# A change to a kernel

A Trainium2 kernel in raw Bass. Each change is traced through the code before it is run; then its result is given, and at the end why.

## The inputs

From the reference program:

~~~python
D_MODEL = 1024
BATCH = 1
SEQ = 1024
DEPTH = 1
CHUNK = 64
PLE_DIM = 256
EPS = 1e-6
LRU_WIDTH = D_MODEL // 2
LRU_BLOCKS = 8
LRU_BLOCK = LRU_WIDTH // LRU_BLOCKS
CONV_WIDTH = 4
LRU_C = 8.0
N_Q_HEADS = 8
N_KV_HEADS = 2
HEAD_DIM = 64
Q_GROUP = N_Q_HEADS // N_KV_HEADS
WINDOW = 128
WINDOW_CHUNKS = WINDOW // CHUNK
ATTN_WIDTH = N_Q_HEADS * HEAD_DIM
KV_WIDTH = N_KV_HEADS * HEAD_DIM
MIX_WIDTH = LRU_WIDTH + ATTN_WIDTH
IN_WIDTH = 2 * LRU_WIDTH + ATTN_WIDTH + 2 * KV_WIDTH
D_FF = 4 * D_MODEL
NEG_INF = -1e30
kernel_name = "hymba_rglru_swa_sink_alibi_block"
_drawn_inputs = setup_inputs
def setup_inputs(seed: int = 0) -> dict:
    key = jax.random.key(seed)
    ks = jax.random.split(key, 24)
    f32 = jnp.float32
    def nrm(k, shape, scale):
        return jax.random.normal(k, shape, f32) * scale
    def gain(k, shape):
        return 1.0 + 0.05 * jax.random.normal(k, shape, f32)
    a0 = jax.random.uniform(ks[10], (DEPTH, LRU_WIDTH), f32, 0.9, 0.999)
    base = a0 ** (1.0 / LRU_C)
    lam = jnp.log(base) - jnp.log1p(-base)
    return {
        "x": nrm(ks[0], (BATCH, SEQ, D_MODEL), 1.0),
        "p": nrm(ks[1], (DEPTH, BATCH, SEQ, PLE_DIM), 1.0),
        "g_mix": gain(ks[2], (DEPTH, D_MODEL)),
        "w_in": nrm(ks[3], (DEPTH, D_MODEL, IN_WIDTH), D_MODEL ** -0.5),
        "w_conv": nrm(ks[4], (DEPTH, CONV_WIDTH, LRU_WIDTH), CONV_WIDTH ** -0.5),
        "b_conv": nrm(ks[5], (DEPTH, LRU_WIDTH), 0.02),
        "w_lru_a": nrm(ks[6], (DEPTH, LRU_BLOCKS, LRU_BLOCK, LRU_BLOCK), LRU_BLOCK ** -0.5),
        "b_lru_a": nrm(ks[7], (DEPTH, LRU_WIDTH), 0.02),
        "w_lru_i": nrm(ks[8], (DEPTH, LRU_BLOCKS, LRU_BLOCK, LRU_BLOCK), LRU_BLOCK ** -0.5),
        "b_lru_i": nrm(ks[9], (DEPTH, LRU_WIDTH), 0.02),
        "lru_lambda": lam,
        "sinks": nrm(ks[11], (DEPTH, N_Q_HEADS), 0.5),
        "g_lru_out": gain(ks[12], (DEPTH, LRU_WIDTH)),
        "g_attn_out": gain(ks[13], (DEPTH, ATTN_WIDTH)),
        "w_out": nrm(ks[14], (DEPTH, MIX_WIDTH, D_MODEL), MIX_WIDTH ** -0.5),
        "g_ffn": gain(ks[15], (DEPTH, D_MODEL)),
        "w_ff1": nrm(ks[16], (DEPTH, D_MODEL, D_FF), D_MODEL ** -0.5),
        "w_ff2": nrm(ks[17], (DEPTH, D_FF, D_MODEL), D_FF ** -0.5),
        "g_ple": gain(ks[18], (DEPTH, D_MODEL)),
        "w_ple_gate": nrm(ks[19], (DEPTH, D_MODEL, D_MODEL), D_MODEL ** -0.5),
        "w_ple_proj": nrm(ks[20], (DEPTH, PLE_DIM, D_MODEL), PLE_DIM ** -0.5),
        "g_final": gain(ks[21], (D_MODEL,)),
    }
def setup_inputs(seed=0):
    import zlib
    import numpy as np
    out = dict(_drawn_inputs(seed))
    spreads = {}
    factors = {'b_lru_a': 21.369, 'b_lru_i': 8.0, 'g_ple': 25.929}
    for name, (base, spread) in spreads.items():
        noise = np.random.default_rng([zlib.crc32(name.encode()), seed]).standard_normal(out[name].shape)
        drawn = base * np.exp(spread * noise) if base else spread * noise
        out[name] = __import__('jax').numpy.asarray(drawn.astype(out[name].dtype))
    for name, factor in factors.items():
        out[name] = (out[name] * factor).astype(out[name].dtype)
    return out
~~~

## The kernel

This version passes the check below. Parts that the changes do not touch are left out, as marked.

~~~python
from contextlib import ExitStack
import numpy as np
import concourse.bass as bass
from concourse import mybir
F32 = mybir.dt.float32
F32R = mybir.dt.float32r
ALU = mybir.AluOpType
ACT = mybir.ActivationFunctionType
AX = mybir.AxisListType
P = 128
SEQ = 1024
D = 1024
KD = D // P
HALF = SEQ // 2
# ... lines 15 to 37 left out
PARTS = ((0, HALF), (HALF, HALF // 2), (HALF + HALF // 2, HALF // 2))
LAST = len(PARTS) - 1
# ... lines 40 to 52 left out
H_MIX, H_LRU, H_ATT, H_PLE = 0, 16, 24, 32
# ... lines 54 to 57 left out
GATE_TOKENS = (PARTS[0], (HALF, HALF), PARTS[1], PARTS[2])
# ... lines 59 to 63 left out
POOL_OUT, DVE_OUT = (6, 7), range(6)
LAST_HALVES = PARTS[LAST][1] // P
# ... lines 66 to 76 left out
def build(nc, x, p, vectors, gates_w, w_in, w_out, w_ff1, w_ff2, w_ple_gate, w_ple_proj, alibi, out):
    ctx = ExitStack()
    with ctx:
# ... lines 80 to 85 left out
        XT, HH, HL, WH, WL, ST = 0, 32 * KB, 64 * KB, 96 * KB, 112 * KB, 128 * KB
        T, Y, G, Q = 144 * KB, 160 * KB, 176 * KB, 192 * KB
        KV = 208 * KB
        xT = at("xT", XT, [P, KD, SEQ])
        h_hi = at("h_hi", HH, [P, KD, SEQ], F32R)
# ... lines 91 to 122 left out
        t_hi = {1: at("t1_hi", G + 8 * KB, [P, LT, HALF], F32R), 2: at("t2_hi", T, [P, LT, HALF], F32R),
                3: h_hi[:, 0:LT, 0:HALF], 4: at("t4_hi", Q + 8 * KB, [P, LT, HALF], F32R)}
# ... lines 125 to 136 left out
        r_fin = at("r_fin", KV, [P, SEQ])
# ... lines 138 to 145 left out
        for name, shape in (("r_mix", [P, SEQ]), ("ident", [P, P]), ("ones", [P, P]), ("vec", [P, NVEC]),
# ... lines 147 to 153 left out
        r_mix, ident, ones, vec = (small[n] for n in ("r_mix", "ident", "ones", "vec"))
# ... lines 155 to 158 left out
        (v_mix, v_conv, v_bconv, v_ba, v_bi, v_lam, v_lru, v_att, v_ffn, v_ple, v_fin, sink) = (
            vec[:, VEC[n]] for n in VEC)
        c_tanh, c_exp = lam[:, 4, :], lam[:, 5, :]
        bank = [ctx.enter_context(nc.psum_tensor(f"bank{i}", [P, HALF], F32)) for i in range(8)]
        x_in = [sem(f"x_in{i}") for i in range(8)]
        stage_in = [sem(f"stage_in{i}") for i in range(STAGES)]
        vec_in, gatew_in, bias_in, p_in = sem("vec_in"), sem("gatew_in"), sem("bias_in"), sem("p_in")
        pw_in, pw_high, pw_ready, pp_kept = sem("pw_in"), sem("pw_high"), sem("pw_ready"), sem("pp_kept")
        last_square = sem("last_square")
        first_w_in, first_x_in, third_x_in, last_done = (
            sem(n) for n in ("first_w_in", "first_x_in", "third_x_in", "last_done"))
        first_high, first_low = sem("first_high"), sem("first_low")
        out_ready = [sem(f"out_ready{k}") for k in range(KD)]
# ... lines 172 to 178 left out
        w_high, h_high, sq_done, rms_done, lam_exp, gates_sig, lru_tanh, lru_exp, lru_root = (
            sem(n) for n in ("w_high", "h_high", "sq_done", "rms_done", "lam_exp", "gates_sig", "lru_tanh",
# ... lines 181 to 199 left out
        fin_diagonal, fin_spread, fin_kept = (sem(n) for n in ("fin_diagonal", "fin_spread", "fin_kept"))
# ... lines 201 to 203 left out
        def half(hf):
            return slice(hf * HALF, (hf + 1) * HALF)
# ... lines 206 to 258 left out
        def gate_block(i, n):
            m = n ^ i
            return slice(m * HD, (m + 1) * HD)
        def place(s):
            return (s % 2, s // 2) if s < 4 else (s // 2, s % 2)
        def piece_free(eng, n):
            if n < 2:
                eng.wait_ge(main_done, 6 + 2 * n)
            elif n < IN_PIECES:
                eng.wait_ge(main_done, 4 * (n + 1))
            elif n < IN_PIECES + 2:
                eng.wait_ge(main_done, L0 + 8 * (n - IN_PIECES + 1))
            else:
                eng.wait_ge(main_done, A0 + 12 + 4 * (n - IN_PIECES - 2))
        def tokens(part):
            return slice(PARTS[part][0], sum(PARTS[part]))
        def span(n):
            return (half(n % 2), HALF) if n < SS_FIN else (tokens(n - SS_FIN), PARTS[n - SS_FIN][1])
        def ring_tile(ring, q):
            return ring[:, q % RING, :] if q < SQ_BY[SS_FIN] else ring[:, q % RING, 0:PARTS[LAST][1]]
        def result(k, part):
            return xT[:, k, tokens(part)]
        def cell(q):
            m, t = CELLS[q]
# ... lines 283 to 292 stand in the diff
            first = tokens(LAST).start + c * P
            return r_fin[:, first:first + P]
        def cell_square(q):
            return sq2[:, (SQ_BY[SS_FIN - 1] + q) % RING, 0:cell(q)[3]]
        def add_square(eng, n, i, ring, total):
            q = SQ_BY[n] - SQ_TILES[n] + i
            if n >= 2 and i == 0:
                eng.wait_ge(ss_done, n - 1)
            eng.wait_ge(sq_done, q + 1)
            if q >= 1:
                eng.wait_ge(sq_used, q)
            dst, src = total[:, span(n)[0]], ring_tile(ring, q)
            if i == 0:
                eng.tensor_copy(dst, src).then_inc(sq_used, 1)
            else:
                eng.tensor_tensor(dst, dst, src, ALU.add).then_inc(sq_used, 1)
        block = ctx.enter_context(nc.Block())
        @block.sync
        def _(sp):
            def load_x(i):
                hf, k = i // 4, 2 * (i % 4)
                sp.dma_start(xT[:, k:k + 2, half(hf)], x.rearrange("(k p) t -> p k t", p=P)[:, k:k + 2, half(hf)]
                             ).then_inc(x_in[i], 16)
            def load_half(s, src):
                if s >= STAGES:
                    sp.wait_ge(w_split, s - STAGES + 1)
                sp.dma_start(stage[:, s % STAGES, :], src).then_inc(stage_in[s % STAGES], 16)
            def load_piece(n, w, i):
# ... lines 321 to 327 stand in the diff
                    x_in[1] if k == 2 else third_x_in, 16)
            for s in range(1, 4):
                if s > 1:
                    load_x(s)
                load_half(s, w_in[place(s)])
            for i in range(4, 8):
                load_x(i)
            for n in range(2, IN_PIECES):
                load_piece(n, w_in, n)
                if n == 2:
                    sp.dma_start(gate_w[:, :, :, :], gates_w).then_inc(gatew_in, 16)
            load_piece(IN_PIECES, w_out, 0)
            sp.wait_ge(y_normed, LT)
            sp.dma_start(bias[:, :], alibi).then_inc(bias_in, 16)
            for i in range(1, OUT_PIECES):
                load_piece(IN_PIECES + i, w_out, i)
            load_piece(FF_FIRST, w_ff1, 0)
            load_piece(FF_FIRST + 1, w_ff2, 0)
            def load_w1(b):
                for h in range(2):
                    sp.dma_start(w_raw[:, FF_FIRST % 2, h * HP:(h + 1) * HP], w_ff1[b, h]).then_inc(w1_in, 16)
            def load_w2(b):
                sp.wait_ge(ff2_done, 16 * b)
                for h in range(2):
                    sp.dma_start(w_raw[:, (FF_FIRST + 1) % 2, h * HP:(h + 1) * HP], w_ff2[b, h]).then_inc(w2_in, 16)
            sp.wait_ge(ff1_done, 4)
            load_w1(1)
            load_w2(1)
            with sp.Fori(2, FF_BLOCKS) as b:
                sp.wait_ge(prod_done, PRODUCTS * b - PRODUCTS)
                load_w1(b)
                load_w2(b)
            sp.wait_ge(prod_done, PRODUCTS * (FF_BLOCKS - 2) + 3)
            sp.dma_start(pT[:, :, :], p.rearrange("(k q) t -> q k t", q=P)).then_inc(p_in, 16)
            for h in range(2):
                sp.dma_start(pw_raw[:, h * HP:(h + 1) * HP], w_ple_proj[0, h]).then_inc(pw_in, 16)
            sp.wait_ge(prod_done, PRODUCTS * (FF_BLOCKS - 2) + 5)
            for i in range(GATE_PIECES):
                load_half(2 * (GATE_FIRST + i), w_ple_gate[i, 0])
                if i == 0:
                    sp.wait_ge(u_scaled, 4 * (FF_BLOCKS - 1))
                load_half(2 * (GATE_FIRST + i) + 1, w_ple_gate[i, 1])
            out_tiles = out.rearrange("(k p) t -> p k t", p=P)
            for part in range(LAST):
                for pair in range(KD // 2):
                    k = 2 * pair
                    sp.wait_ge(out_ready[k], part + 1)
                    sp.wait_ge(out_ready[k + 1], part + 1)
                    sp.dma_start(out_tiles[:, k:k + 2, tokens(part)], result(slice(k, k + 2), part)
                                 ).then_inc(out_done[pair], 16)
            for run in SP_STORES:
                for k in range(run.start, run.stop):
                    sp.wait_ge(out_ready[k], LAST + 1)
                sp.dma_start(out_tiles[:, run, tokens(LAST)], result(run, LAST)).then_inc(last_done, 16)
            for pair in range(KD // 2):
                sp.wait_ge(out_done[pair], 16 * LAST)
            sp.wait_ge(last_done, 16 * (len(SP_STORES) + len(ACT_STORES)))
        @block.gpsimd
        def _(pool):
            pool.memset(ident[:, :], 0.0).then_inc(pool_chain, 1)
            pool.memset(ones[:, :], 1.0).then_inc(consts, 1)
# ... lines 389 to 401 left out
            def probs(u):
                pool.wait_ge(den_done, u + 1)
                e = prob[:, u % 2, :].rearrange("p (b k) -> p b k", k=P)
                pool.tensor_tensor(e, e, den[:, u % 2, :].unsqueeze(2).to_broadcast([P, 8, P]),
                                   ALU.mult).then_inc(p_ready, 1)
# ... lines 407 to 461 left out
                w2_low(b)
                w1_low(b + 1)
            w2_low(FF_BLOCKS - 1)
            sums(SS_PLE, sq2, acc2)
            low(2 * GATE_FIRST)
            low(2 * GATE_FIRST + 1)
            total_rest(pool, SS_PLE)
            low(2 * (GATE_FIRST + 1))
            low(2 * (GATE_FIRST + 1) + 1)
            sums(SS_PLE + 1, sq2, acc2)
            total_rest(pool, SS_PLE + 1)
            def final_add(q):
                m, t, tok, _ = cell(q)
                if m == 0:
                    pool.wait_ge(ss_done, SS_PLE + t + 1)
                pool.wait_ge(sq_done, SQ_BY[SS_FIN - 1] + q + 1)
                pool.wait_ge(sq_used, SQ_BY[SS_FIN - 1] + q)
                dst = acc2[:, tok]
                if m == 0:
                    pool.tensor_copy(dst, cell_square(q)).then_inc(sq_used, 1)
                else:
                    pool.tensor_tensor(dst, dst, cell_square(q), ALU.add).then_inc(sq_used, 1)
            for q in range(len(CELLS) - 2):
                final_add(q)
# ... lines 486 to 491 stand in the diff
        def _(pe):
            def passes(o, whi, wlo, hh, hl, first, last, onto=False):
                pe.matmul(o, whi, hh, start=first, stop=False, skip_group_check=onto)
                pe.matmul(o, whi, hl, start=False, stop=False, skip_group_check=onto)
                return pe.matmul(o, wlo, hh, start=False, stop=last, skip_group_check=onto)
            def group(g, n, kt, m, hf, k_h, h_first, ready, middle=None):
                cols = PIECE // kt
                o, before = main_bank(g)
                o = o[:, :]
                if before is not None:
                    pe.wait_ge(main_free, before + 1)
                for k in range(kt):
                    if ready and k == 0:
                        pe.wait_ge(w_split, 2 * n + 1)
                    if ready and k == kt // 2:
                        pe.wait_ge(w_split, 2 * n + 2)
                    if h_first is not None:
                        pe.wait_ge(h_ready, h_first + k + 1)
                    if middle is not None and k == kt // 2:
                        middle()
                    c = k * cols + m * P
                    sl = [w[:, n % 2, c:c + P] for w in (w_hi, w_lo)]
                    hh, hl = h_hi[:, k_h + k, half(hf)], h_lo[:, k_h + k, half(hf)]
                    last = passes(o, sl[0], sl[1], hh, hl, k == 0, k == kt - 1)
                last.then_inc(main_done, 1)
            def first_half():
                pe.wait_ge(first_high, 1)
                pe.wait_ge(h_high, H_MIX + 1)
                for m in range(2):
                    pe.matmul(bank[m][:, :], w_hi[:, 0, m * P:(m + 1) * P], h_hi[:, 0, half(0)], start=True,
                              stop=False)
                pe.wait_ge(first_low, 1)
                for m in range(2):
                    pe.matmul(bank[m][:, :], w_lo[:, 0, m * P:(m + 1) * P], h_hi[:, 0, half(0)], start=False,
                              stop=False)
                pe.wait_ge(h_ready, H_MIX + 1)
# ... lines 528 to 530 left out
                for s in range(4):
# ... lines 532 to 534 left out
                    for k in range(4 * h + (s == 0), 4 * h + 4):
                        if s == 0 and k == 2:
                            pe.wait_ge(w_split, 1)
                        if n == 0:
                            pe.wait_ge(h_ready, H_MIX + k + 1)
                        for m in range(2):
                            c = k * 256 + m * P
                            last = passes(bank[2 * n + m][:, :], w_hi[:, n, c:c + P], w_lo[:, n, c:c + P],
                                          h_hi[:, k, half(0)], h_lo[:, k, half(0)], k == 0, k == KD - 1)
                            if k == KD - 1:
                                last.then_inc(main_done, 1)
            def sum_rows(n, total, b):
                if n >= 1:
                    pe.wait_ge(rms_done, n)
                tok, width = span(n)
                if n in SPLIT_SUMS:
# ... lines 551 to 553 left out
                    pe.matmul(bank[b][:, 0:width], ones_r[:, :], hi, start=True, stop=False)
                    pe.matmul(bank[b][:, 0:width], ones_r[:, :], lo, start=False, stop=True).then_inc(ss_done, 1)
                else:
                    pe.wait_ge(sq_used, SQ_BY[n])
                    pe.matmul(bank[b][:, 0:width], ones[:, :], total[:, tok], start=True, stop=True
# ... lines 559 to 628 left out
            for _ in range(WARM):
                pe.matmul(bank[7][:, 0:P], ones[:, :], ones[:, :], start=True, stop=True)
            pe.wait_ge(consts, 3)
            first_half()
            for g in range(4, IN_GROUPS):
# ... lines 634 to 643 left out
                group(g, n, KD, m, hf, 0, H_MIX + KD if g == 4 else None, g >= 8 and g % 4 == 0, middle)
# ... lines 645 to 673 left out
            def product(b, i):
# ... lines 675 to 683 left out
                hh, hl = right(i, h_hi, t_hi), right(i, h_lo, t_lo)
# ... lines 685 to 689 left out
                for hf in range(2):
                    pe.wait_ge(u_ready, 4 * b + (2 * hf + 2 + RING_FREE))
                    for m in range(KD):
                        q = KD * hf + m
                        o = bank[4 + q % 4][:, :]
                        pe.wait_ge(y_added, 16 * b + (q + 1))
                        for k in range(2):
                            c = k * D + m * P
                            hh, hl = u_hi[:, k, half(hf)], u_lo[:, k, half(hf)]
                            last = passes(o, w_hi[:, n2, c:c + P], w_lo[:, n2, c:c + P], hh, hl, k == 0, k == 1)
                        last.then_inc(ff2_done, 1)
            pe.sem_inc(relu_done, 4)
            pe.sem_inc(y_added, 4)
            pe.wait_ge(rms_done, SS_ATT + 2)
            pe.wait_ge(w_split, 2 * (FF_FIRST + 1))
            for hf in range(2):
                for m in range(2):
                    pe.wait_ge(relu_done, 2 * hf + m + 1)
                pe.wait_ge(main_free, A0 + (14, 16)[hf])
                for k, m in [(k, m) for k in range(KD) for m in range(2)]:
                    if m == 0:
                        pe.wait_ge(ffn_ready, KD * hf + k + 1)
                    c = k * 256 + m * P
                    last = passes(bank[FIRST_FF[2 * hf + m]][:, :], w_hi[:, n1, c:c + P], w_lo[:, n1, c:c + P],
# ... lines 714 to 720 stand in the diff
            ff2(0)
            pe.wait_ge(relu_done, 4 + 4)
            for i in range(PRODUCTS):
                if i in (1, 2, 3, 6):
                    pe.wait_ge(t_ready[(0, 2, 1, 3, 0, 0, 4)[i]], LT)
                product(1, i)
            pe.wait_ge(w2_split, 2)
            ff2(1)
            with pe.Fori(2, FF_BLOCKS) as b:
                for i in range(PRODUCTS):
                    if i < 4:
                        pe.wait_ge((c11_read, u2_made, c12_made, c21_made)[i], b - 1)
                    product(b, i)
                pe.wait_ge(w2_split, 2 * b)
                ff2(b)
            pe.wait_ge(c11_read, FF_BLOCKS - 1)
            pe.wait_ge(u2_made, FF_BLOCKS - 1)
            pe.wait_ge(c12_made, FF_BLOCKS - 1)
            pe.wait_ge(c21_made, FF_BLOCKS - 1)
            def gate(q, middle=None):
                m, t, tok, width = cell(q)
                n = GATE_FIRST + m // 2
                if q >= 4:
                    pe.wait_ge(gate_scaled, q - 3)
                elif q < 2:
                    pe.wait_ge(pp_kept, 4 + q + 1)
                o = bank[GATE_BANKS[q % 4]][:, 0:width]
                for k in range(KD):
# ... lines 749 to 755 left out
                    last = passes(o, w_hi[:, slot(n), c:c + P], w_lo[:, slot(n), c:c + P],
                                  h_hi[:, k, tok], h_lo[:, k, tok], k == 0, k == KD - 1)
                last.then_inc(gate_done, 1)
            def project(j, m, tok, width):
# ... lines 760 to 773 left out
                for k in range(2):
                    c = k * D + m * P
                    last = passes(o[:, 0:width], pw_hi[:, c:c + P], pw_lo[:, c:c + P],
# ... lines 777 to 782 left out
            for q in range(0, len(CELLS), 2):
                gate(q)
                gate(q + 1, (lambda: sum_rows(SS_FIN + 1, acc2, 4)) if q == 16 else None)
                for i in (q, q + 1):
                    m, t, tok, width = cell(i)
                    if t > 0:
                        project(KD + LATE_CELLS.index(CELLS[i]), m, tok, width)
                if q == 2:
                    sum_rows(SS_PLE + 1, acc2, 4)
                if q == 12:
                    sum_rows(SS_FIN, acc2, 4)
            n = SS_FIN + LAST
            tok, width = span(n)
            pe.wait_ge(gate_scaled, len(CELLS) - 1)
            pe.wait_ge(sq_used, SQ_BY[n] - 2)
            pe.wait_ge(rms_done, n)
            def column_sums(c, src, first, last):
                return pe.matmul(bank[FIN_BANKS[c]][:, 0:1], src[:, c * P:(c + 1) * P], ones[:, 0:1], start=first, stop=last)
            for _ in range(WARM_END):
                pe.matmul(bank[5][:, 0:P], ones[:, :], ones[:, :], start=True, stop=True)
            for c in range(LAST_HALVES):
                column_sums(c, acc2[:, tok], True, False)
            pe.wait_ge(sq_done, SQ_BY[n] - 1)
            for c in range(LAST_HALVES):
                column_sums(c, ring_tile(sq2, SQ_BY[n] - 2), False, False)
# ... lines 808 to 817 stand in the diff
                n, h = place(s)
                act.wait_ge(stage_in[s % STAGES], stage_count(s))
                o = h * HP
                hi = w_hi[:, slot(n), o:o + HP]
                act.activation(hi, stage[:, s % STAGES, :], ACT.Copy).then_inc(w_high, 1)
            def stage_count(s):
                return 16 * (s // STAGES + 1)
            def split_high(i, src, scale, k, hf):
                dst = h_hi[:, k, half(hf)]
                if H_ATT <= i < H_PLE:
                    dst = by_chunk(dst)
                if scale is None:
                    act.activation(dst, src, ACT.Copy).then_inc(h_high, 1)
                else:
                    act.activation(dst, src, ACT.Copy, scale=scale).then_inc(h_high, 1)
            def square(q, ring, src):
                if q >= RING:
                    act.wait_ge(sq_used, q - RING + 1)
                act.activation(ring_tile(ring, q), src, ACT.Square).then_inc(sq_done, 1)
            def unit_square(u):
                act.wait_ge(o_read, u + 1)
                square(SQ_BY[SS_ATT - 1] + u, sq, qT[:, 2 * u:2 * u + 2, :, :].rearrange("p c j q -> p (c j q)"))
            def total_head(n):
                src, hi, _ = total_parts(n)
                act.wait_ge(sq_used, SQ_BY[n])
                act.activation(hi, src, ACT.Copy).then_inc(total_high, 1)
            def root(n, b, dst, width):
                act.wait_ge(ss_done, n + 1)
                tok, cols = span(n)
# ... lines 847 to 859 stand in the diff
                if hf == 0 and k == 3:
                    act.wait_ge(third_x_in, 16)
# ... lines 862 to 868 stand in the diff
            mix_high(2, 0)
            mix_square(0, 0)
            mix_high(3, 0)
            high(1)
            for k in range(1, 4):
                mix_square(k, 0)
            mix_high(4, 0)
            high(2)
            mix_high(5, 0)
            mix_square(4, 0)
            mix_high(6, 0)
            mix_square(5, 0)
            mix_high(7, 0)
            high(3)
            mix_square(6, 0)
            mix_square(7, 0)
            for k in range(KD):
                mix_high(k, 1)
                mix_square(k, 1)
                if k == 1:
                    act.activation(ones_r[:, :], ones[:, :], ACT.Copy).then_inc(ones_ready, 1)
                    total_head(SS_MIX)
            root(SS_MIX, 7, r_mix, D)
            total_head(SS_MIX + 1)
# ... lines 893 to 914 left out
            for g in range(IN_GROUPS):
# ... lines 916 to 938 left out
                if 22 <= g < 26:
# ... lines 940 to 943 left out
                    act.activation(v[:, c:c + 4, :], bank[6 + i % 2][:, :].rearrange("p (c d) -> p c d", d=P), ACT.Copy
# ... lines 945 to 964 left out
            for u in range(UNITS):
# ... lines 966 to 968 left out
                act.activation(probT[:, 0:512], bank[6][:, :], ACT.Copy).then_inc(pt0_read, 1)
                if u == 0:
                    lru_high(1)
                if u == UNITS - 1:
                    act.wait_ge(pt_done, 2 * UNITS)
                    act.activation(probT[:, 512:1024], bank[7][:, :], ACT.Copy).then_inc(pt1_read, 1)
# ... lines 975 to 999 left out
            def ffn_split(k, hf):
# ... lines 1001 to 1003 left out
                act.activation(h_hi[:, k, half(hf)], xT[:, k, half(hf)], ACT.Copy, scale=v_ffn[:, k:k + 1]
                               ).then_inc(ffn_high, 1)
            def ffn_scale(k, hf):
# ... lines 1007 to 1009 left out
                act.activation(raw_h(k, hf), xT[:, k, half(hf)], ACT.Copy, scale=v_ffn[:, k:k + 1]
                               ).then_inc(ffn_scaled, 1)
            def ffn_square(k, hf):
                act.wait_ge(main_free, A0 + 8 * hf + k + 1)
                square(SQ_BY[SS_FFN + hf] - 8 + k, sq, xT[:, k, half(hf)])
# ... lines 1015 to 1055 left out
            def t_high_part(i):
                for k in range(LT):
# ... lines 1058 to 1060 left out
                    act.activation(t_hi[i][:, k, :], t_raw[i][:, k, :], ACT.Copy).then_inc(t_high[i], 1)
            def w1_high_part(b, i):
# ... lines 1063 to 1066 left out
                act.activation(left(i, w_hi, s_hi), left(i, w_raw, s_raw), ACT.Copy).then_inc(w1_high, 1)
# ... lines 1068 to 1071 left out
            def embedding_high():
                act.wait_ge(p_in, 16)
                for i in range(4):
                    act.activation(pT_hi[:, i % 2, half(i // 2)], pT[:, i % 2, half(i // 2)], ACT.Copy
                                   ).then_inc(pp_high, 1)
                act.wait_ge(pw_in, 32)
                for h in range(2):
                    o = slice(h * HP, (h + 1) * HP)
                    act.activation(pw_hi[:, o], pw_raw[:, o], ACT.Copy).then_inc(pw_high, 1)
            def ff_block(b, last=False):
# ... lines 1082 to 1084 left out
                act.activation(relu[:, 0, :], bank[0][:, :], ACT.Copy).then_inc(p1_read, 1)
                act.wait_ge(w2_in, 32 * b)
                for h in range(2):
                    o = slice(h * HP, (h + 1) * HP)
                    act.activation(w_hi[:, (FF_FIRST + 1) % 2, o], w_raw[:, (FF_FIRST + 1) % 2, o], ACT.Copy
                                   ).then_inc(w2_high, 1)
                act.wait_ge(prod_done, done + 3)
                act.activation(relu[:, 1, :], bank[3][:, :], ACT.Copy).then_inc(p5_read, 1)
# ... lines 1093 to 1095 left out
                act.activation(late[:, 0, :], bank[0][:, :], ACT.Copy).then_inc(c11_read, 1)
# ... lines 1097 to 1117 left out
            def ple_high(k, hf):
                act.wait_ge(y_added, 4 + 16 * (FF_BLOCKS - 1) + KD * hf + k + 1)
                split_high(H_PLE + KD * hf + k, xT[:, k, half(hf)], v_ple[:, k:k + 1], k, hf)
                square(SQ_BY[SS_PLE + hf] - 8 + k, sq2, xT[:, k, half(hf)])
            def keep(m):
                act.wait_ge(ple_done, m + 1)
                act.activation(kept[:, m, :], bank[m % 4][:, :], ACT.Copy).then_inc(pp_kept, 1)
# ... lines 1125 to 1145 left out
            def final_square(q):
# ... lines 1147 to 1149 left out
                act.activation(cell_square(q), xT[:, m, tok], ACT.Square).then_inc(sq_done, 1)
            def final_scale(k):
# ... lines 1152 to 1155 left out
                x_k = xT[:, k, tokens(LAST)]
                act.activation(scaled(k), x_k, ACT.Copy, scale=v_fin[:, k:k + 1]).then_inc(x_scaled, 1)
            for q in range(len(CELLS)):
                if q in (14, 17):
                    root(SS_FIN + (q == 17), 4, r_fin, D)
                sigmoid(q)
                if q == 0:
                    total_head(SS_PLE + 1)
                if q == 3:
                    root(SS_PLE + 1, 4, r_mix, D)
                if q in (5, 7):
                    act.wait_ge(gate_done, q + 1)
                    gate_high(GATE_FIRST + 2 + (q == 7))
                if q == len(CELLS) - 1:
                    act.activation(lam[:, 2, :], ones[:, 0:LT], ACT.Sqrt)
                    final_square(q - 1)
                    final_scale(KD - 2)
                elif q % 2 == 1:
                    final_square(q - 1)
                    final_square(q)
                if 16 <= q < 19:
                    for k in (2 * (q - 16), 2 * (q - 16) + 1):
                        final_scale(k)
            for c in range(LAST_HALVES):
                act.wait_ge(ss_done, SS_FIN + LAST + c + 1)
# ... lines 1181 to 1186 stand in the diff
                act.dma_start(out.rearrange("(k p) t -> p k t", p=P)[:, run, tokens(LAST)], result(run, LAST)
                              ).then_inc(last_done, 16)
        @block.vector
        def _(dve):
            chained = [0]
            def link(ins):
                chained[0] += 1
                ins.then_inc(dve_chain, 1)
                dve.wait_ge(dve_chain, chained[0])
            def split_low(i, src, scale, k, hf):
                dve.wait_ge(h_high, i + 1)
                o, hi = h_lo[:, k, half(hf)], h_hi[:, k, half(hf)]
                if H_ATT <= i < H_PLE:
                    o, hi = by_chunk(o), by_chunk(hi)
                if scale is None:
                    dve.tensor_tensor(o, src, hi, ALU.subtract).then_inc(h_ready, 1)
                else:
                    dve.scalar_tensor_tensor(out=o, in0=src, scalar=scale, in1=hi, op0=ALU.mult,
                                             op1=ALU.subtract).then_inc(h_ready, 1)
            def w_low(s):
                n, h = place(s)
                o = h * HP
                dve.wait_ge(w_split, s)
                dve.wait_ge(w_high, s + 1)
# ... lines 1211 to 1215 left out
            def evac(g):
# ... lines 1217 to 1229 left out
                dve.tensor_tensor(dst, src, r, ALU.mult).then_inc(main_free, 1)
            def decay():
# ... lines 1232 to 1235 left out
                link(dve.tensor_tensor(z, z, e, ALU.mult))
                link(dve.tensor_tensor(z2, z, z, ALU.mult))
                link(dve.tensor_scalar(s, z2, 1.0 / 15.0, None, ALU.mult))
                for d in (13.0, 11.0, 9.0, 7.0, 5.0, 3.0):
                    link(dve.scalar_tensor_tensor(out=s, in0=s, scalar=1.0 / d, in1=z2, op0=ALU.add, op1=ALU.mult))
                link(dve.scalar_tensor_tensor(out=s, in0=s, scalar=1.0, in1=z, op0=ALU.add, op1=ALU.mult))
                link(dve.tensor_scalar(e, v_lam, -1.0, 0.0, ALU.mult, ALU.max))
                link(dve.scalar_tensor_tensor(out=s, in0=s, scalar=2.0, in1=e, op0=ALU.mult, op1=ALU.add))
                dve.tensor_scalar(c_tanh, s, 4.0, None, ALU.mult).then_inc(dve_chain, 1)
                chained[0] += 1
                dve.wait_ge(dve_chain, chained[0])
                dve.tensor_scalar(c_exp, s, -8.0, None, ALU.mult).then_inc(lam_ready, 1)
            def conv(j):
# ... lines 1249 to 1251 left out
                o, x_j = yl(j), lx(j)
                link(dve.tensor_scalar(o, x_j, v_conv[:, 12 + j:13 + j], v_bconv[:, j:j + 1], ALU.mult, ALU.add))
                for s in (1, 2, 3):
                    c = 4 * (3 - s) + j
                    ins = dve.scalar_tensor_tensor(out=o[:, s:], in0=x_j[:, 0:SEQ - s], scalar=v_conv[:, c:c + 1],
                                                   in1=o[:, s:], op0=ALU.mult, op1=ALU.add)
                    if s < 3:
                        link(ins)
                    else:
                        ins.then_inc(conv_done, 1)
            def decays(j):
                dve.wait_ge(lru_exp, j + 1)
                link(dve.scalar_tensor_tensor(out=lru_u[:, :], in0=lru_r[:, :], scalar=1.0, in1=lru_u[:, :],
                                              op0=ALU.add, op1=ALU.mult))
                link(dve.tensor_scalar(lru_r[:, :], lru_u[:, :], -1.0, 1.0, ALU.mult, ALU.add))
                link(dve.scalar_tensor_tensor(out=lru_u[:, :], in0=lru_r[:, :], scalar=1.0, in1=lru_u[:, :],
                                              op0=ALU.add, op1=ALU.mult))
                dve.tensor_scalar(lru_u[:, :], lru_u[:, :], 1e-34, None, ALU.max).then_inc(lru_m2, 1)
                dve.wait_ge(conv_done, j + 1)
                dve.wait_ge(gates_done, 4 * j + 4)
                link(dve.tensor_tensor(yl(j), lru_i[:, :], yl(j), ALU.mult))
            def states(j):
                dve.wait_ge(lru_root, j + 1)
                link(dve.tensor_tensor(yl(j), yl(j), lru_u[:, :], ALU.mult))
# ... lines 1276 to 1285 stand in the diff
            mix_low(1, 0)
            dve.wait_ge(w_high, 1)
            dve.tensor_tensor(w_lo[:, 0, QP:HP], stage[:, 0, QP:HP], w_hi[:, 0, QP:HP], ALU.subtract
                              ).then_inc(w_split, 1)
            mix_low(2, 0)
            add_square(dve, SS_MIX, 0, sq, acc)
            mix_low(3, 0)
            w_low(1)
            for k in range(1, 4):
                add_square(dve, SS_MIX, k, sq, acc)
            mix_low(4, 0)
            w_low(2)
            mix_low(5, 0)
            add_square(dve, SS_MIX, 4, sq, acc)
            mix_low(6, 0)
            add_square(dve, SS_MIX, 5, sq, acc)
            mix_low(7, 0)
            w_low(3)
            add_square(dve, SS_MIX, 6, sq, acc)
            add_square(dve, SS_MIX, 7, sq, acc)
            dve.scalar_tensor_tensor(out=lam[:, 0, :], in0=v_lam, scalar=-1.0, in1=v_lam, op0=ALU.mult,
                                     op1=ALU.max).then_inc(lam_abs, 1)
            link(dve.tensor_scalar(nsink[:, :], sink, -1.0, None, ALU.mult))
            for k in range(KD):
# ... lines 1310 to 1324 left out
            def multiply_y(j):
                dve.wait_ge(gelu_done, j + 1)
                dve.wait_ge(state_done, j + 1)
                dve.tensor_tensor(yl(j), yl(j), gl[:, j, :], ALU.mult).then_inc(y_done, 1)
            def norm_y(hf):
                for j in range(LT):
                    dve.wait_ge(sq_done, SQ_BY[SS_LRU + hf] - 3 + j)
                    dve.scalar_tensor_tensor(out=yl(j)[:, half(hf)], in0=yl(j)[:, half(hf)],
                                             scalar=v_lru[:, j:j + 1], in1=r_lru[:, half(hf)],
                                             op0=ALU.mult, op1=ALU.mult).then_inc(y_normed, 1)
# ... lines 1335 to 1338 left out
            def softmax_front(u):
# ... lines 1340 to 1342 left out
                for g in range(NKV):
                    dve.wait_ge(s_done, 2 * u + g + 1)
                    dve.scalar_tensor_tensor(
# ... lines 1346 to 1348 left out
                        op0=ALU.mult, op1=ALU.add).then_inc(s_read, 1)
# ... lines 1350 to 1357 left out
                link(dve.scalar_tensor_tensor(out=nm, in0=nm, scalar=-1.0, in1=nsink[:, :], op0=ALU.mult,
# ... lines 1359 to 1369 left out
            def add_l(g):
                n, hf, m = g // 8, (g % 8) // 4, g % 4
                dve.wait_ge(main_done, L0 + g + 1)
                dst = xT[:, 4 * n + m, half(hf)]
# ... lines 1374 to 1408 left out
            def att_norm(hf, tiles=range(LT)):
                for j in tiles:
                    dve.wait_ge(sq_done, SQ_BY[SS_ATT + hf])
                    dve.scalar_tensor_tensor(out=q_tile(j, hf), in0=q_tile(j, hf), scalar=v_att[:, j:j + 1],
                                             in1=by_chunk(r_mix[:, half(hf)]), op0=ALU.mult, op1=ALU.mult
# ... lines 1414 to 1458 left out
            def add_a(g):
                hf, k = g // 8, g % 8
                dve.wait_ge(main_done, A0 + g + 1)
                dst = xT[:, k, half(hf)]
                dve.tensor_tensor(dst, main_bank(A0 + g)[0][:, :], dst, ALU.add).then_inc(main_free, 1)
            def ffn_low(k, hf):
                dve.wait_ge(ffn_high, KD * hf + k + 1)
                dve.scalar_tensor_tensor(out=h_lo[:, k, half(hf)], in0=xT[:, k, half(hf)], scalar=v_ffn[:, k:k + 1],
                                         in1=h_hi[:, k, half(hf)], op0=ALU.mult, op1=ALU.subtract
# ... lines 1468 to 1497 left out
            def first_relu(j):
# ... lines 1499 to 1501 left out
                dve.scalar_tensor_tensor(out=relu[:, j % 2, :], in0=bank[FIRST_FF[j]][:, :], scalar=0.0,
                                         in1=r_ffn[:, half(j // 2)], op0=ALU.max, op1=ALU.mult
# ... lines 1504 to 1532 left out
            def relu_scale(c, hf):
                return dve.scalar_tensor_tensor(out=c, in0=c, scalar=0.0, in1=r_ffn[:, half(hf)], op0=ALU.max,
                                                op1=ALU.mult).then_inc(u_scaled, 1)
# ... lines 1536 to 1570 left out
            def add_ff(b, q):
                hf, m = q // KD, q % KD
                dve.wait_ge(ff2_done, 16 * b + (q + 1))
                dst = xT[:, m, half(hf)]
# ... lines 1575 to 1609 left out
            for q in range(16):
# ... lines 1611 to 1620 left out
                elif q >= KD:
                    k = q - KD
                    split_low(H_PLE + k, xT[:, k, half(0)], v_ple[:, k:k + 1], k, 0)
            for i in range(6):
                split_low(H_PLE + KD + i, xT[:, i, half(1)], v_ple[:, i:i + 1], i, 1)
            invert(SS_PLE, r_mix)
            def gate_scale(q):
                _, _, tok, width = cell(q)
# ... lines 1629 to 1631 left out
                dve.tensor_tensor(gt[:, q % 2, 0:width], bank[GATE_BANKS[q % 4]][:, 0:width], r_mix[:, tok], ALU.mult
                                  ).then_inc(gate_scaled, 1)
            def gate_add(q):
                m, t, tok, width = cell(q)
                g, x_q = gt[:, q % 2, 0:width], xT[:, m, tok]
# ... lines 1637 to 1640 left out
                else:
                    j = KD + LATE_CELLS.index(CELLS[q])
                    dve.wait_ge(ple_done, j + 1)
                    projected = bank[2 + j % 2][:, 0:width]
                dve.tensor_tensor(g, projected, g, ALU.mult).then_inc(x_gated, 1)
                dve.wait_ge(x_gated, 2 * q + 1)
                dve.tensor_tensor(x_q, x_q, g, ALU.add).then_inc(x_gated, 1)
            def out_tile(k, part):
                dve.scalar_tensor_tensor(out=result(k, part), in0=xT[:, k, tokens(part)], scalar=v_fin[:, k:k + 1],
                                         in1=r_fin[:, tokens(part)], op0=ALU.mult, op1=ALU.mult
                                         ).then_inc(out_ready[k], 1)
            for q in range(0, len(CELLS), 2):
                gate_scale(q)
                if q == 0:
                    for i in range(6, KD):
                        split_low(H_PLE + KD + i, xT[:, i, half(1)], v_ple[:, i:i + 1], i, 1)
                if q == 14:
                    invert(SS_FIN, r_fin)
# ... lines 1659 to 1667 left out
                if q == 16:
                    invert(SS_FIN + 1, r_fin)
                gate_add(q)
                gate_add(q + 1)
                if q == 2:
                    invert(SS_PLE + 1, r_mix)
                if q in (4, 6):
                    for h in range(2):
                        w_low(2 * (GATE_FIRST + 2 + (q == 6)) + h)
                if q == 14:
                    for k in (0, 1):
                        out_tile(k, 0)
                if q == 16:
                    out_tile(5, 0)
            q = len(CELLS) - 1
            x_last = xT[:, cell(q)[0], cell(q)[2]]
            dve.wait_ge(x_gated, 2 * (q + 1))
            dve.wait_ge(sq_used, SQ_BY[SS_FIN - 1] + q - 1)
            dve.tensor_tensor(cell_square(q), x_last, x_last, ALU.mult).then_inc(last_square, 1)
            for k in range(2, KD - 2):
                out_tile(k, 1)
            dve.wait_ge(rms_done, SS_FIN + LAST + LAST_HALVES)
            columns = lam[:, 3, 0:LAST_HALVES]
            dve.reciprocal(columns, columns).then_inc(fin_ready, 1)
            dve.wait_ge(fin_ready, 1)
            for c in range(LAST_HALVES):
                dve.tensor_scalar(fin_diag(c), ident[:, :], fin_column(c), None, ALU.mult).then_inc(fin_diagonal, 1)
# ... lines 1695 to 1703 stand in the diff
                                  ).then_inc(out_ready[k], 1)
def kernel(**inputs):
    import concourse.bacc as bacc
    from concourse.bass_utils import run_bass_kernel_spmd
    f = {n: np.asarray(a) for n, a in inputs.items()}
    def pieces(w, kt):
        rows, cols = w.shape
        c = PIECE // kt
        w = w.reshape(rows // (kt * P), 2, kt // 2, P, cols // c, c)
        return np.ascontiguousarray(w.transpose(0, 4, 1, 3, 2, 5).reshape(-1, 2, P, HP))
    heads = np.arange(ATT).reshape(NKV, NQ // NKV, HD).transpose(1, 0, 2).ravel()
    w_in = f["w_in"][0]
    o2, o3 = 2 * LRU, 2 * LRU + ATT
    w_in = np.concatenate([w_in[:, :o2], w_in[:, o3:], w_in[:, o2:o3][:, heads]], axis=1)
    w_out = np.concatenate([f["w_out"][0][:LRU], f["w_out"][0][LRU:][heads]], axis=0)
    gates_w = np.zeros((P, 2, LT, P), np.float32)
    for i, n in enumerate(("w_lru_a", "w_lru_i")):
        for j in range(LT):
            for b in range(2):
                gates_w[b * HD:(b + 1) * HD, i, j, b * HD:(b + 1) * HD] = f[n][0, 2 * j + b]
    sinks = f["sinks"][0].reshape(NKV, 1, 2, 2).repeat(2, axis=1).transpose(3, 0, 1, 2).reshape(2, 1, 8).repeat(
        HD, axis=1).reshape(P, 8)
    columns = {n: f[n].reshape(-1, P).T for n in VEC if n != "sinks"}
    columns["g_attn_out"] = f["g_attn_out"][0][heads].reshape(-1, P).T
    columns["sinks"] = sinks
    arrays = {
        "x": np.ascontiguousarray(f["x"][0].T),
        "p": np.ascontiguousarray(f["p"][0, 0].T),
        "vectors": np.ascontiguousarray(np.concatenate([columns[n] for n in VEC], axis=1)),
# ... lines 1733 to 1752 left out
~~~

## The check

Each version is built for the chip and then run in the instruction-level simulator with its race detector on. The run must end, and the outputs must be finite and agree with the reference within bounds. A version can fail by a data race, a semaphore race, a deadlock, NaN or inf, wrong values, a read of memory that it has not written, or a refusal by the build. The simulator fills memory that was never written with NaN and refuses most reads of bytes that still belong to an earlier tile.

## Change 1, to the kernel above

~~~diff
--- before.py
+++ after.py
@@ -283,10 +283,7 @@
             first, width = GATE_TOKENS[t]
             return m, t, slice(first, first + width), width
         def scaled(k):
-            width = PARTS[LAST][1]
-            if k in POOL_OUT:
-                return xT[:, k, tokens(LAST)]
-            return bank[(7, 0, 1)[k // 2]][:, k % 2 * width:(k % 2 + 1) * width]
+            return xT[:, k, tokens(LAST)]
         def fin_column(c):
             return lam[:, 3, c:c + 1]
         def fin_diag(c):
@@ -321,7 +318,7 @@
                 for h in range(2):
                     load_half(2 * n + h, w[i, h])
             sp.dma_start(stage[:, 0, 0:QP], w_in[0, 0, :, 0:QP]).then_inc(first_w_in, 16)
-            sp.dma_start(xT[:, 1, half(0)], x[P:2 * P, half(0)]).then_inc(x_in[0], 16)
+            sp.dma_start(vec[:, :], vectors).then_inc(vec_in, 16)
             sp.dma_start(stage[:, 0, QP:HP], w_in[0, 0, :, QP:HP]).then_inc(stage_in[0], 16)
             for k in (2, 3):
                 sp.dma_start(xT[:, k, half(0)], x[k * P:(k + 1) * P, half(0)]).then_inc(
@@ -486,6 +483,7 @@
             pool.wait_ge(x_scaled, KD)
             pool.wait_ge(fin_kept, 1)
             for k in POOL_OUT:
+                pool.wait_ge(out_ready[k], LAST)
                 pool.tensor_tensor(result(k, LAST), xT[:, k, tokens(LAST)], r_fin[:, tokens(LAST)], ALU.mult
                                    ).then_inc(out_ready[k], 1)
         @block.tensor
@@ -714,7 +712,7 @@
                                   h_hi[:, k, half(hf)], h_lo[:, k, half(hf)], k == 0, k == KD - 1)
                     if k == KD - 1:
                         last.then_inc(ff1_done, 1)
-                    if hf == 0 and m == 1 and k == 6:
+                    if hf == 1 and m == 1 and k == 0:
                         sum_rows(SS_FFN + 1, acc, 7)
             pe.wait_ge(rms_done, SS_FFN + 2)
             pe.wait_ge(w_split, 2 * (FF_FIRST + 2))
@@ -808,10 +806,11 @@
             pe.wait_ge(last_square, 1)
             for c in range(LAST_HALVES):
                 column_sums(c, ring_tile(sq2, SQ_BY[n] - 1), False, True).then_inc(ss_done, 1)
-            for c in range(LAST_HALVES):
-                pe.wait_ge(fin_diagonal, c + 1)
-                pe.matmul(bank[6][:, c * P:(c + 1) * P], ones[:, :], fin_diag(c), start=True, stop=True
-                          ).then_inc(fin_spread, 1)
+            for b in (6, 7):
+                for c in range(LAST_HALVES):
+                    pe.wait_ge(fin_diagonal, c + 1)
+                    pe.matmul(bank[b][:, c * P:(c + 1) * P], ones[:, :], fin_diag(c), start=True, stop=True
+                              ).then_inc(fin_spread, 1)
         @block.scalar
         def _(act):
             def high(s):
@@ -847,13 +846,12 @@
                 act.activation(dst[:, tok], bank[b][:, 0:cols], ACT.Sqrt, bias=eps[:, 0:1],
                                scale=1.0 / width).then_inc(rms_done, 1)
             act.dma_start(xT[:, 0, half(0)], x[0:P, half(0)]).then_inc(first_x_in, 16)
-            act.dma_start(vec[:, :], vectors).then_inc(vec_in, 16)
+            act.dma_start(xT[:, 1, half(0)], x[P:2 * P, half(0)]).then_inc(x_in[0], 16)
             act.wait_ge(consts, 3)
             act.activation(lam[:, 2, :], ones[:, 0:LT], ACT.Square)
             act.wait_ge(first_w_in, 16)
             act.activation(w_hi[:, 0, 0:QP], stage[:, 0, 0:QP], ACT.Copy).then_inc(first_high, 1)
             act.wait_ge(vec_in, 16)
-            act.wait_ge(first_x_in, 16)
             def mix_high(k, hf):
                 if (k % 2 == 0) if hf or k > 1 else (k == 1):
                     act.wait_ge(x_in[4 * hf + k // 2], 16)
@@ -862,7 +860,7 @@
                 split_high(H_MIX + KD * hf + k, xT[:, k, half(hf)], v_mix[:, k:k + 1], k, hf)
             def mix_square(k, hf):
                 square(KD * hf + k, sq, xT[:, k, half(hf)])
-            mix_high(0, 0)
+            act.wait_ge(h_high, H_MIX + 1)
             mix_high(1, 0)
             act.wait_ge(stage_in[0], 16)
             act.activation(w_hi[:, 0, QP:HP], stage[:, 0, QP:HP], ACT.Copy).then_inc(w_high, 1)
@@ -1181,6 +1179,8 @@
                 act.activation(fin_column(c), bank[FIN_BANKS[c]][:, 0:1], ACT.Sqrt, bias=eps[:, 0:1], scale=1.0 / D
                                ).then_inc(rms_done, 1)
             final_scale(KD - 1)
+            act.wait_ge(fin_spread, 2 * LAST_HALVES)
+            act.activation(r_fin[:, tokens(LAST)], bank[7][:, 0:PARTS[LAST][1]], ACT.Copy).then_inc(fin_kept, 1)
             for run in ACT_STORES:
                 for k in range(run.start, run.stop):
                     act.wait_ge(out_ready[k], LAST + 1)
@@ -1276,10 +1276,12 @@
                 dve.tensor_tensor_scan(yl(j), lru_r[:, :], yl(j), 0.0, ALU.mult, ALU.add).then_inc(state_done, 1)
             dve.memset(kT[:, 0:PAD], 0.0).then_inc(pads_ready, 1)
             dve.memset(vT[:, 0:PAD], 0.0).then_inc(pads_ready, 1)
+            dve.wait_ge(vec_in, 16)
+            dve.wait_ge(first_x_in, 16)
+            dve.tensor_scalar(h_hi[:, 0, half(0)], xT[:, 0, half(0)], v_mix[:, 0:1], None, ALU.mult).then_inc(h_high, 1)
             dve.wait_ge(first_high, 1)
             dve.tensor_tensor(w_lo[:, 0, 0:QP], stage[:, 0, 0:QP], w_hi[:, 0, 0:QP], ALU.subtract
                               ).then_inc(first_low, 1)
-            dve.wait_ge(vec_in, 16)
             def mix_low(k, hf):
                 split_low(H_MIX + KD * hf + k, xT[:, k, half(hf)], v_mix[:, k:k + 1], k, hf)
             mix_low(0, 0)
@@ -1695,9 +1697,7 @@
             for k in range(KD - 2, KD):
                 out_tile(k, 1)
             dve.wait_ge(fin_spread, LAST_HALVES)
-            r_last = r_fin[:, tokens(LAST)]
-            dve.tensor_copy(r_last, bank[6][:, 0:PARTS[LAST][1]]).then_inc(fin_kept, 1)
-            dve.wait_ge(fin_kept, 1)
+            r_last = bank[6][:, 0:PARTS[LAST][1]]
             dve.wait_ge(x_scaled, KD - 2)
             for k in DVE_OUT:
                 dve.tensor_tensor(result(k, LAST), scaled(k), r_last, ALU.mult
~~~

### Trace

1. Hunks in order.
- `scaled(k)`: becomes `xT[:, k, tokens(LAST)]` for every k; the halves of banks 7, 0 and 1 go out of use.
- SP start: the x tile 1 load (`x_in[0]`) is replaced by the `vec` load (`vec_in`).
- Pool tail: adds `wait_ge(out_ready[k], LAST)` for k = 6, 7.
- PE first FF block: `sum_rows(SS_FFN + 1, acc, 7)` moves from hf 0, m 1, k 6 to hf 1, m 1, k 0.
- PE tail: the spread goes to banks 6 and 7; `fin_spread` reaches 4.
- ACT start: loads x tile 1, drops the `first_x_in` wait, and replaces `mix_high(0, 0)` with a wait on `h_high`.
- ACT tail: copies bank 7 to `r_fin[:, tokens(LAST)]` and increments `fin_kept`.
- DVE start: waits for `vec_in` and `first_x_in`, then writes `h_hi[:, 0, half(0)]`.
- DVE tail: `r_last` is bank 6; its copy and `fin_kept` wait go.

2. Starting loads. `x_in[0]` still gets one 16 and `vec_in` one 16, each from one DMA. The two DMAs write different tensors. `mix_high(1, 0)` takes the `k == 1` arm and waits for `x_in[0]` at 16. DVE waits for both `vec_in` and `first_x_in` before `tensor_scalar(h_hi..., xT[:, 0, half(0)], v_mix[:, 0:1], ...)`, so both inputs have landed.

3. Does ACT still have tile 0 before `mix_square(0, 0)`? Its own `first_x_in` wait is gone. It waits for `h_high` at 1, an increment attached to the DVE instruction that ran after the `first_x_in` wait. The chain is DMA, DVE, ACT, so the read is covered. `v_mix` in ACT is covered by the retained `vec_in` wait.

4. Is `h_high` now a semaphore with two racing producers? DVE gives the value 1. ACT waits for 1 before `mix_high(1, 0)` makes it 2. No ACT increment can come first. PE's wait for 1 and `split_low(0)`'s wait for 1 can be met only by DVE's. That latter wait also covers DVE reading its own `h_hi` result. Each later `mix_high` keeps its number.

5. Cycle at the start? ACT produces `first_high` before it waits for `h_high`. DVE produces `h_high` before it waits for `first_high`. Neither wait stands ahead of the other's producer. The operand is an SBUF fp32 tensor with a [P, 1] scalar and an F32R output; DVE already writes `w_lo` tiles used beside `w_hi` in matmuls, and `h_hi` is declared F32R, so the split pair remains x*v - h_hi.

6. Moved `sum_rows`. Could bank 7 hold a running group? The new place lies after m 0, k 0 and m 1, k 0 of hf 1, which opened `bank[FIRST_FF[2]]` and `bank[FIRST_FF[3]]`. The definition of `FIRST_FF` is left out. The old order constrains it: the sum wrote bank 7 in hf 0, ACT read it in `root`, and no `rms_done` wait stood before hf 1's `start=True` writes. Bank 7 in entries 2 or 3 would have been an unordered write against that read. In entries 0 or 1, the old sum would have cleared a running group. So bank 7 is in neither pair, and its next use in `ff2` is behind `pe.wait_ge(rms_done, SS_FFN + 2)`.

7. Could the later sum close a cycle? PE now first needs `relu_done` 3 and 4, `main_free` A0 + 16, and `ffn_ready` 8 and 9. The `pe.sem_inc(relu_done, 4)` meets the first two. `main_free` comes from `add_a`, which needs only projection results. `ffn_ready` 9 comes from `ffn_low(0, 1)` after `ffn_high` 9; the printed `ffn_split` and `ffn_low` use `v_ffn`, not `r_ffn`. A cycle would need ACT or DVE to stand at the second FFN root or inversion before making tile 9. The call order there is left out, so this remains an unclosed risk, not a finding.

8. In-place scaling. `CELLS` is left out, but gate-piece and sum positions fit 20 cells, the last four being m 4 to 7 at t 3. Trips: q 16 scales k 0, 1; q 17 squares cells 16 and 17 and then scales 2, 3; q 18 scales 4, 5; q 19 squares cell 18 and then scales 6. Does a scale overwrite x before its square? For m 4, the square at q 17 precedes the scale at q 18 on ACT; the waits in `final_scale`, which must order the two, are left out. Tiles 0 to 3 were squared in earlier cells. Tile 7 is squared on DVE, `last_square` gates PE's sums, and ACT scales tile 7 only after waiting for those `ss_done` counts.

9. Other readers of those columns: `out_tile` uses tokens(0) and tokens(1), and the stores of parts 0 and 1 do likewise. The source was already xT, so RAW order with `gate_add` is needed as before; its waits in `final_scale` are left out and unchanged. DVE's outputs for k 0 to 5 wait for `x_scaled` 6, which ACT reaches in the order 0 to 5.

10. Tail matmuls. `fin_diag(c)` lies inside `r_fin[:, tokens(LAST)]`, exactly what ACT now overwrites. Can ACT do so while PE still reads the diagonals? PE runs b 6 c 0, b 6 c 1, b 7 c 0, b 7 c 1, giving 1, 2, 3, 4. ACT waits for `2 * LAST_HALVES` = 4, so all four reads are over. DVE waits for 2, which means bank 6 is complete, since matmuls finish in program order. DVE reads bank 6 while PE writes bank 7: different banks, no collision.

11. Was bank 7 free? Old scaled tiles are gone from it. Its last printed DVE reader is `add_ff`, well before `fin_diagonal`. `GATE_BANKS` and `FIN_BANKS` are left out; the old `scaled(0)` occupied bank 7 from q 16 to the end, which excludes a late gate or column sum there. The copy width is 256 fp32, within the 256 columns written.

12. Removed DVE wait on `fin_kept`. DVE no longer reads `r_fin` at LAST; it reads bank 6 after `fin_spread` 2. Each output instruction has one PSUM input and one SBUF input, legal for DVE. Pool reads only SBUF: xT after `x_scaled` 8 and `r_fin` after ACT's `fin_kept`.

13. Does moving `fin_kept` to ACT loosen `out_ready[6]` and `[7]`? DVE issues `out_tile(6, 1)` and `(7, 1)` after the diagonals, and ACT's copy does not depend on them. Pool could otherwise add its increment early and satisfy SP's wait for 2. The new `pool.wait_ge(out_ready[k], LAST)` holds Pool until 2, DVE's two increments for parts 0 and 1. Pool then gives 3, the value awaited by the last stores. DVE needs nothing from Pool there, so no cycle appears.

14. Weighing. The riskiest new access is ACT's write over the diagonals, closed by `act.wait_ge(fin_spread, 2 * LAST_HALVES)`. The shared `out_ready` counts are closed by Pool's wait. The only open point is a deadlock around the delayed FFN sum, dependent on unseen order. The forecast is a pass.

Verdict before the run: it passes the check (chance of passing: 84 in 100).

### Result

The version passed the check. It also gave the right result on a Trainium2 chip.

## Why change 1 passed

A near version failed with a semaphore race:

~~~text
SemaphoreRace: Pool (I-619) increments semaphore 133:out_ready6 from 2 to 3 and is not ordered after SP (I-262)'s wait for it >= 2, which can be met by DVE (I-5923) (incremented it to 2) and also by this update: on hardware the wait may pass after either.
~~~

From that version to this one:

~~~diff
--- before.py
+++ after.py
@@ -484,4 +484,5 @@
             pool.wait_ge(fin_kept, 1)
             for k in POOL_OUT:
+                pool.wait_ge(out_ready[k], LAST)
                 pool.tensor_tensor(result(k, LAST), xT[:, k, tokens(LAST)], r_fin[:, tokens(LAST)], ALU.mult
                                    ).then_inc(out_ready[k], 1)
~~~

`fin_kept` used to come from DVE, after `out_tile(6, 1)` and `out_tile(7, 1)` in program order. That kept Pool's last increments of `out_ready[6]` and `out_ready[7]` behind DVE's. Now ACT gives `fin_kept` after its copy of bank 7. That copy needs `fin_spread` at 4, which comes from the diagonals, and DVE makes those before the two output tiles.

SP waits for `part + 1`, so for 2 at part 1. Without the added line, Pool could supply an increment that meets this wait while DVE's part 1 result is missing. The near version lacks only `pool.wait_ge(out_ready[k], LAST)`. Its message names this: Pool's update "from 2 to 3" is not ordered after SP's wait for `>= 2`, which DVE's or Pool's update can meet.

With LAST = 2, Pool now waits for 2 first, so SP's wait for 2 cannot depend on Pool, and Pool supplies the third. The rule comes from the message. Tiles 0 to 5 have DVE as their only printed source.

The diagonals inside `r_fin[:, tokens(LAST)]` are protected by `act.wait_ge(fin_spread, 2 * LAST_HALVES)`.

The trace in hindsight. The forecast was right. Step 13 decided it: it saw that ACT's copy does not depend on the two DVE output tiles, and that Pool's wait for 2 restores the order. The recount holds: two DVE increments, then Pool's third; `fin_spread` 4 for ACT and 2 for DVE; `x_scaled` 6 and 8. Step 7 left open a cycle around the moved FFN sum; the pass settles that, and the chip run gave the right result. Steps 7, 8, 9 and 11 rest partly on left-out lines: the FFN call order, `CELLS`, the waits in `final_scale`, and `GATE_BANKS` with `FIN_BANKS`.

To carry over. When a semaphore that gates one engine's increment moves to another producer, check each count which that increment shares with the old producer. An intermediate wait must not be reachable by the later engine's increment.
